# Hybrid decoder step: state-space mixer, windowed attention and product-key memory

A Trainium2 kernel in raw Bass, and a series of changes to it. Each change is traced through the code, then its result is given.

`schedule` lists the work as items, and `Plan` walks that list once, giving every PSUM job a bank, a count in `filled` (which `po` jobs do not raise), the engine and count that will drain it, and in `before` the drain that must precede a refill. The tensor engine fills banks behind `enter`, while the vector and scalar engines open them with `full` and release them with `drain`; score banks count on their own drain semaphore, `drained["S"]`. Constants sit in `small`, loaded by two DMAs on the scalar queue that meet at column `cut` and signal `tables_in` and `small_in`. The gpsimd queue gathers memory rows by index, and weights pass through the eight-slot ring `wring`. `xT` holds the transposed input and is overwritten tile by tile in `do_xt` before the query products of `do_wq` read it.

## The inputs

The reference program's inputs, by name, type and shape:

~~~text
x_prompt: float32 [1, 512, 1024]
x_sample: float32 [8, 8, 1024]
cache_k_win: float32 [1, 8, 128, 2, 64]
cache_v_win: float32 [1, 8, 128, 2, 64]
state_ssm_re: float32 [1, 8, 32, 64]
state_ssm_im: float32 [1, 8, 32, 64]
w_in: float32 [1, 1024, 3328]
b_in: float32 [1, 3328]
ssm_a_re: float32 [1, 32, 64]
ssm_a_im: float32 [1, 32, 64]
ssm_log_dt: float32 [1, 32]
ssm_b_re: float32 [1, 32, 64, 16]
ssm_b_im: float32 [1, 32, 64, 16]
ssm_c_re: float32 [1, 32, 16, 64]
ssm_c_im: float32 [1, 32, 16, 64]
ssm_d: float32 [1, 512]
w_glu: float32 [1, 512, 2048]
b_glu: float32 [1, 2048]
attn_sinks: float32 [1, 8]
w_attn_up: float32 [1, 512, 1024]
w_out: float32 [1, 1024, 1024]
ln1_g: float32 [1, 1024]
ln1_b: float32 [1, 1024]
peer_wq: float32 [1, 1024, 1024]
peer_k1: float32 [1, 8, 128, 64]
peer_k2: float32 [1, 8, 128, 64]
peer_u: float32 [1, 16384, 1024]
peer_v: float32 [1, 16384, 1024]
ln2_g: float32 [1, 1024]
ln2_b: float32 [1, 1024]
~~~

## The kernel

This version passes the check below. Parts that the changes do not touch are left out, as marked.

~~~python
import math
from contextlib import ExitStack
import numpy as np
import concourse.bass as bass
from concourse import mybir
F32, U32 = mybir.dt.float32, mybir.dt.uint32
ALU, ACT = mybir.AluOpType, mybir.ActivationFunctionType
AX = mybir.AxisListType.X
DM, SEQ, NSEQ, STEP, PAST = 1024, 512, 8, 8, 1024
SSM, G, GC, NS = 512, 32, 16, 64
NH, NKV, HD, WIN, ROPE = 8, 2, 64, 128, 16
HP = NH // NKV
NE, KEYS, TOPK, HALF = 16384, 128, 16, 64
TOK = NSEQ * STEP + SEQ
CH = TOK // STEP
GP = G // 2
KT = DM // 128
ALPHA, EPS, NEG = 2.0 ** 0.25, 1e-5, -1e30
TILES = [(0, 64)] + [(64 + 128 * j, 128) for j in range(4)]
GROUPS = [[1, 0], [2, 3, 4]]
GC0 = [(0, 192), (192, 384)]
CHUNKS = [(0, 24), (24, 48)]
ORDER = [1, 0, 2, 3, 4]
RING = 8
U_RING, V_RING = (4, 10), (5, 11)
V_LAG = 4
V_SHARE = {1: [2] * 7 + [5] * 9, 0: [5] * 2 + [3] * 4 + [1] * 2}
TOPS_AT = (10, 12, 14, 16, 18, 20, 22, 23, 24, 25)
DR = 8
CHK = 4
_SMALL = [("bu", 4), ("ident", 128), ("fold", 64), ("are", GP), ("aim", GP), ("ldt", GP), ("bb", 2 * GP * GC),
          ("cc", 2 * GP * GC), ("k12", NH * KEYS), ("maskp", 2 * WIN), ("masks", 2 * (WIN + 64)),
          ("rope", 5 * ROPE), ("h0", 2 * GP * NSEQ), ("bgs", 8), ("bga", 8), ("bglu", 16),
          ("sinkp", NH), ("sinks", NKV), ("dskip", G * GC), ("iota", TOPK), ("bqkv", 768)]
SM, _c = {}, 0
for _n, _w in _SMALL:
    SM[_n] = (_c, _c + _w)
    _c += _w
SMC = _c
def n_slots(t):
    return 64 if t == 0 else 128
def schedule():
    s = [("tables",), ("u",), ("ut",), ("uc",), ("qkv", 0), ("qkv", 1), ("turn", 0), ("turn", 1), ("wt",), ("k",), ("ws",),
         ("rec",), ("ss",), ("gates", 0, 0), ("gates", 0, 1), ("pvs",), ("s", 0, 0), ("gates", 0, 2), ("gates", 0, 3), ("pv", 0, 0),
         ("s", 0, 1), ("gates", 0, 4), ("gates", 0, 5), ("pv", 0, 1), ("gates", 0, 6), ("gates", 0, 7), ("y", 0, 0), ("y", 0, 1), ("ht", 0)]
    s += [("merge", 0, m) for m in range(8)]
    s += [("wo", 1), ("wo", 0), ("y", 1, 0), ("xt", 1), ("xt", 0)] + [("wq", 0, h) for h in range(4)] + [("sc", 1, 0)]
    s += [("y", 1, 1), ("ht", 1)] + [("wq", 0, h) for h in range(4, 8)]
    s += [("top", 1, h) for h in range(4)] + [("sc", 1, 1), ("choose", 1, 0)]
    first = [[("top", 1, h)] for h in range(4, 8)] + [[("choose", 1, 1)]]
    tops = [[("sc", 0, 0), ("top", 0, 0)]] + [[("top", 0, h)] for h in (1, 2, 3)] + [[("choose", 0, 0)], [("sc", 0, 1), ("top", 0, 4)]]
    tops += [[("top", 0, h)] for h in (5, 6, 7)] + [[("choose", 0, 1), ("fold",)]]
    mix = [[("qkv", 2)], [("qkv", 3)], [("qkv", 4)], [("turn", 2), ("turn", 3), ("turn", 4), ("s", 1, 0)]]
    parts = [(j, kv) for j in range(1, 4) for kv in range(2)]
    for n, (j, kv) in enumerate(parts):
        mix.append([("pv", j, kv)] + ([("s", *parts[n + 1])] if n + 1 < len(parts) else []))
    for m in range(8):
        mix += [[("gates", 1, m)], [("merge", 1, m)]]
    mix += [[("wo", 2)], [("wo", 3), ("xt", 2)], [("wo", 4), ("xt", 3)], [("xt", 4), ("wq", 1, 0)]]
    mix += [[("wq", 1, h)] for h in range(1, 8)]
    mix += [[("sc", 2, 0), ("sc", 2, 1), ("top", 2, 0)]] + [[("top", 2, h)] for h in (1, 2, 3)]
    mix += [[("choose", 2, 0)]] + [[("top", 2, h)] for h in range(4, 8)] + [[("choose", 2, 1)]]
    b = []
    for n, entry in enumerate(mix):
# ... lines 65 to 101 left out
def item_jobs(item):
# ... lines 103 to 137 left out
    if k == "sc":
        return [(("sc", a[0], side, a[1]), "S", []) for side in range(2)]
    if k == "last":
        return [(("po", a[0], hf), "D", []) for hf in range(2)]
    return []
class Plan:
    def __init__(self):
        self.items = schedule()
        self.filled, self.drained, self.before, self.bank = {}, {}, {}, {}
        self.passed, self.index, self.pieces, self.last_use = {}, {}, [], {}
        scores = self.items.index(("sc", ORDER[0], 0))
        scores_read = 0
        last, n, counts, turn, kinds = {}, 0, {"D": 0, "A": 0, "S": 0}, 0, {}
        for at, item in enumerate(self.items):
            kinds[item[0]] = kinds.get(item[0], 0) + 1
            self.index[item] = kinds[item[0]]
            for key, who, pieces in item_jobs(item):
                if key[0] == "po":
                    bank = 6 + key[2]
                elif key[0] == "sc":
                    bank = key[2] + (4 if key[3] == 0 or key[1] < 2 else 2)
                elif at < scores:
                    bank, turn = turn % 8, turn + 1
                else:
                    bank, turn = turn % 4, turn + 1
                n += key[0] != "po"
                counts[who] += 1
                self.filled[key], self.drained[key], self.bank[key] = n, (who, counts[who]), bank
                self.before[key] = last.get(bank)
                last[bank] = (who, counts[who])
                for p in pieces:
                    p = (int(p[0]), *p[1:]) if len(p) == 3 else (0, *p)
                    if p not in self.last_use:
                        self.pieces.append(p)
                    self.last_use[p] = key
            if item[0] == "top" and item[2] % 4 == 3:
                scores_read += 2
            self.passed[item] = (n, counts["D"], counts["A"], scores_read)
def hybrid_step(nc, io):
# ... lines 177 to 180 left out
    with ctx:
        def sb(name, shape, dt=F32):
            return ctx.enter_context(nc.sbuf_tensor(name, shape, dt))
        def sem(name):
            return ctx.enter_context(nc.semaphore(name))
# ... lines 186 to 189 left out
        R = sb("region", [128, 31944])
# ... lines 191 to 197 left out
        def s(name, *dims):
            a, b = SM[name]
            v = small[:, a:b]
            if len(dims) == 2:
                v = v.rearrange("p (a b) -> p a b", a=dims[0])
            if len(dims) == 3:
                v = v.rearrange("p (a b c) -> p a b c", a=dims[0], b=dims[1])
            return v
# ... lines 206 to 215 left out
        AB = view(0, 2, GP, STEP, GC)
        T1, T2 = view(4096, 8, 9, GC), view(4096 + 1152, 8, 9, GC)
        CA = view(6400, 2, GP, 9, GC)
# ... lines 219 to 224 left out
        U = view(25600, G, CH)
        H = view(27904, 2, GP, CH + 1)
# ... lines 227 to 242 left out
        def q2T(t, h):
            if t > 1:
                return q2B[:, h, rel(t):rel(t) + TILES[t][1]]
            return q2P0[:, h, :] if t else hgT[:, h // 2, 64 * (h % 2):64 * (h % 2) + 64]
# ... lines 247 to 265 left out
        bank = [ctx.enter_context(nc.psum_tensor(f"bank{i}", [128, 512], F32)) for i in range(8)]
# ... lines 267 to 296 left out
        def wait_item(eng, item):
            f, d, a, sc = plan.passed[item]
            eng.wait_ge(filled, f)
            eng.wait_ge(drained["D"], d)
            eng.wait_ge(drained["A"], a)
            if sc:
                eng.wait_ge(drained["S"], sc)
        def group(t):
            return int(t > 1)
        def rel(t):
            return TILES[t][0] - GC0[group(t)][0]
# ... lines 308 to 316 left out
            def __init__(self, beside_mixer, alone):
                self.place, self.nth, self.before, holds = [], [], [], {}
                for q in range(len(on_dve)):
                    p = q % beside_mixer if q < slot_base[2] else (q - slot_base[2]) % alone
                    self.before.append(holds.get(p))
                    self.nth.append(self.nth[holds[p]] + 1 if p in holds else 1)
                    self.place.append(p)
                    holds[p] = q
        u_at, v_at = Ring(*U_RING), Ring(*V_RING)
        def wait_v_used(eng, q):
            eng.wait_ge(v_used_d if on_dve[q] else v_used, by_dve[q] if on_dve[q] else by_pe[q])
        @block.sync
        def _(sp):
            xv = io["xT"].rearrange("(k p) n -> p k n", p=128)
            sp.dma_start(xT[:, :, 0:192], xv[:, :, 0:192]).then_inc(xT_in, 16)
            for i, p in enumerate(pieces):
# ... lines 333 to 336 left out
                if p == (1, "wo", 0):
                    wait_item(sp, ("sc", 0, 1))
                    for t in GROUPS[1]:
                        t0, tn = TILES[t]
# ... lines 341 to 343 left out
        def _(pool):
            nc.gpsimd.memset(Tm[:, :, :], 0.0).then_inc(toep_zero, 1)
            for c, o in (("ckn", "kws"), ("cvn", "vws")):
                pool.dma_start(io[o][:, 0:WIN - STEP, :], io[c][:, STEP:WIN, :]).then_inc(win_out, 16)
# ... lines 348 to 368 left out
            nc.gpsimd.tensor_copy(fin[:, :, :, 0], H[:, :, :, CH]).then_inc(pstep, 1)
            nc.gpsimd.tensor_tensor(st1, H[:, :, :, 0:NSEQ], a8[:, 0].unsqueeze(3).broadcast_to([128, 2, GP, NSEQ]), ALU.mult).then_inc(pstep, 1)
            nc.gpsimd.tensor_tensor(st2, H[:, 1::-1, :, 0:NSEQ], a8[:, 1].unsqueeze(3).broadcast_to([128, 2, GP, NSEQ]),
                                    ALU.mult).then_inc(pstep, 1)
# ... lines 373 to 382 left out
            pool.dma_start(ln1, io["lnp"].rearrange("p (a b) -> p a b", a=4)[:, 0:2, :]).then_inc(ln_in, 16)
            wait_item(pool, ("ht", 1))
            pool.dma_start(ln2, io["lnp"].rearrange("p (a b) -> p a b", a=4)[:, 2:4, :]).then_inc(ln2_in, 16)
            for n, t in enumerate(ORDER):
# ... lines 387 to 389 left out
                if t == 2:
                    wait_item(pool, ("wq", 1, 7))
                ind = idxf if t == 0 else idx[:, n % 2, :]
                def u_row(k):
                    q = base + k
                    if k == 0:
                        pool.wait_ge(idx_s, 2 * n + (2 if t == 0 else 1))
                    if k == 64:
                        pool.wait_ge(idx_s, 2 * n + 2)
                    if u_at.before[q] is not None:
                        pool.wait_ge(dots, u_at.before[q] + 1)
                    pool.indirect_dma_start(ring_u[u_at.place[q]], None, io["pu"],
                                            bass.IndirectOffsetOnAxis(ind[:, k:k + 1], 0)).then_inc(g_u[u_at.place[q]], 16)
                def v_row(k):
                    q = base + k
                    if v_at.before[q] is not None:
                        wait_v_used(pool, v_at.before[q])
                    pool.indirect_dma_start(ring_v[v_at.place[q]], None, io["pv"],
                                            bass.IndirectOffsetOnAxis(ind[:, k:k + 1], 0)).then_inc(g_v[v_at.place[q]], 16)
# ... lines 409 to 415 left out
        def _(pe):
            def enter(key):
                if plan.before[key]:
                    who, n = plan.before[key]
                    pe.wait_ge(drained[who], n)
                return bank[plan.bank[key]]
            def after(key):
                who, n = plan.drained[key]
                pe.wait_ge(drained[who], n)
            def arrived(*p):
                i = piece_no[p]
                pe.wait_ge(w_here[i % RING], 16 * (i // RING + 1))
                return wring[:, i % RING, :]
# ... lines 429 to 438 left out
            def do_ut():
                pe.wait_ge(small_in, 16)
                after(("u", 1, 3))
                for i in range(STEP):
                    b = enter(("ut", i))
                    for m in range(4):
                        last = tr(b[0:CH, 128 * m:128 * m + 128], uT[:, m, i::STEP], ident)
                    last.then_inc(filled, 1)
            def do_uc():
                after(("ut", 7))
                for i in range(8):
                    b = enter(("uc", i))
                    for g in range(4):
                        last = tr(b[:, CH * g:CH * g + CH], u_tok[0:CH, 4 * i + g, :, :].rearrange("p s c -> p (s c)"), ident[0:CH, 0:CH])
                    last.then_inc(filled, 1)
            def do_wt():
                pe.wait_ge(tables_ready, 1)
                for ri in range(2):
                    for i in range(4):
                        b = enter(("wt", ri, i))
                        for g in range(4):
                            last = tr(b[:, 128 * g:128 * g + 128], AB[:, ri, 4 * i + g, :, :].rearrange("p s c -> p (s c)"), ident)
                        last.then_inc(filled, 1)
            def do_k():
                for par in range(2):
                    rows = slice(64 * par, 64 * par + 64)
                    for i in range(4):
                        b = enter(("k", par, i))
                        for g in range(4):
                            for ri in range(2):
                                last = mm(b[0:GC, 128 * g:128 * g + 128], Bb[rows, ri, 4 * i + g, :],
                                          CA[rows, ri, 4 * i + g, 0:STEP, :].rearrange("p j c -> p (j c)"), start=ri == 0, stop=ri == 1)
                        last.then_inc(filled, 1)
            def do_ws():
                for j in (2, 3):
                    after(("wt", 1, j))
                after(("uc", 7))
                for ri in range(2):
                    for i in range(4):
                        b = enter(("ws", ri, i))
                        for g in range(4):
                            for par in range(2):
                                last = mm(b[64 * par:64 * par + 64, CH * g:CH * g + CH], Wm[:, ri, 4 * i + g, 64 * par:64 * par + 64],
                                          U[:, 2 * (4 * i + g) + par, :], start=True, stop=True)
                        last.then_inc(filled, 1)
            def do_y(part, par):
                c0, cn = CHUNKS[part]
                pe.wait_ge(toep_in, 16 * STEP)
                pe.wait_ge(later_states if part else states_ready, 1)
                rows = slice(64 * par, 64 * par + 64)
                for i in range(4):
                    b = enter(("y", part, par, i))
                    for g in range(4):
                        gp = 4 * i + g
                        o = b[0:cn, 128 * g:128 * g + 128]
                        mm(o, U[:, 2 * gp + par, c0:c0 + cn], Tm[:, 2 * gp + par, :], start=True, stop=False)
                        for ri in range(2):
                            last = mm(o, H[rows, ri, gp, c0:c0 + cn], CA[rows, ri, gp, 1:9, :].rearrange("p j c -> p (j c)"),
                                      start=False, stop=ri == 1)
                    last.then_inc(filled, 1)
            def do_ht(part):
                cn = CHUNKS[part][1]
                after(("y", part, 1, 3))
                for m in range(4):
                    for hf in range(2):
                        b = enter(("ht", part, m, hf))
                        for i in range(4):
                            last = tr(b[:, cn * i:cn * i + cn], y_tok[0:cn, 4 * hf + i, 8 * m:8 * m + 8, :].rearrange("p g c -> p (g c)"),
                                      ident[0:cn, 0:cn])
                        last.then_inc(filled, 1)
            def do_qkv(t):
                t0, tn = TILES[t]
                for what, n in (("q", 512), ("kv", 256)):
                    b = enter((what, t))
                    kp = 1024 // n
                    for k in range(KT):
                        w = arrived(group(t), what, k // kp).rearrange("p (k n) -> p k n", n=n)
                        last = mm(b[0:tn, 0:n], xT[:, k, t0:t0 + tn], w[:, k % kp, :], start=k == 0, stop=k == KT - 1)
                    last.then_inc(filled, 1)
            def do_turn(t):
# ... lines 519 to 538 left out
            def do_pvs():
                PT = PTg[0]
# ... lines 541 to 569 left out
            def do_pv(j, kv):
                P, PT = Pg[group(j + 1)], PTg[group(j + 1)]
# ... lines 572 to 595 left out
            def do_gates(g, m):
                rows_of("gs", g, m)
                rows_of("ga", g, m)
            def do_merge(g, m):
                if m == 0:
                    after(("o", 3 if g else 0, 1))
                    after(("ht", g, 3, 1))
                for what in ("gb", "gl", "up"):
                    rows_of(what, g, m)
# ... lines 605 to 622 left out
            def do_wq(g, h):
                c0, cn = GC0[g]
                after(("xt", GROUPS[g][-1], 1))
                b = enter(("wq", g, h))
                w = arrived(g, "wq", h).rearrange("p (k n) -> p k n", k=8)
                for k in range(KT):
                    last = mm(b[:, 0:cn], w[:, k, :], xT[:, k, c0:c0 + cn], start=k == 0, stop=k == KT - 1)
                last.then_inc(filled, 1)
# ... lines 631 to 663 left out
            def do_peer(t, c):
                if c:
                    weigh(t, c - 1)
            def do_last(t):
                weigh(t, n_slots(t) // CHK - 1)
# ... lines 669 to 675 left out
        def _(dve):
            V = nc.vector
            steps = [0]
            def step(ins):
                steps[0] += 1
                ins.then_inc(vstep, 1)
                dve.wait_ge(vstep, steps[0])
            def drain(key, ins):
                who, n = plan.drained[key]
                ins.then_inc(drained[who], 1)
                dve.wait_ge(drained[who], n)
            def full(key):
                dve.wait_ge(filled, plan.filled[key])
                return bank[plan.bank[key]]
            def cmul(out, x, y, t1, t2):
                n = x.shape[2]
                step(V.tensor_tensor(t1, x, y[:, 0:1, :].broadcast_to([128, 2, n]), ALU.mult))
                step(V.tensor_tensor(t2, x[:, 1::-1, :], y[:, 1:2, :].broadcast_to([128, 2, n]), ALU.mult))
                step(V.tensor_tensor(out[:, 0, :], t1[:, 0, :], t2[:, 0, :], ALU.subtract))
                step(V.tensor_tensor(out[:, 1, :], t1[:, 1, :], t2[:, 1, :], ALU.add))
            ta, tb, w, wk, T, E = (cx[:, i, :, :] for i in range(6))
            a_, num = cx[:, 6, :, :], cx[:, 8, :, :]
            def do_tables():
                dve.wait_ge(tables_in, 16)
                dve.wait_ge(astep, 1)
                step(V.tensor_copy(a_[:, 0, :], s("are")))
                step(V.tensor_copy(a_[:, 1, :], s("aim")))
                step(V.scalar_tensor_tensor(out=w, in0=a_, scalar=1.0 / 256, in1=cx[:, 7, 0:1, :].broadcast_to([128, 2, GP]),
                                            op0=ALU.mult, op1=ALU.mult))
                step(V.tensor_scalar(T, w, 1.0 / 8, None, ALU.mult))
                step(V.tensor_scalar(T[:, 0, :], T[:, 0, :], 1.0, None, ALU.add))
                for k in range(7, 0, -1):
                    step(V.tensor_scalar(wk, w, 1.0 / k, None, ALU.mult))
                    cmul(T, wk, T, ta, tb)
                    if k > 1:
                        step(V.tensor_scalar(T[:, 0, :], T[:, 0, :], 1.0, None, ALU.add))
                step(V.tensor_copy(E, T))
                for _ in range(8):
                    step(V.tensor_copy(wk, E))
                    step(V.tensor_scalar(wk[:, 0, :], wk[:, 0, :], 2.0, None, ALU.add))
                    cmul(E, wk, E, ta, tb)
                step(V.tensor_tensor(ta, a_, a_, ALU.mult))
# ... lines 718 to 725 left out
                def over_c(x):
                    return x.unsqueeze(2).broadcast_to([128, GP, GC])
# ... lines 728 to 742 left out
                def outer(out0, out1, x, powers, hf, n, sign):
                    g = slice(8 * hf, 8 * hf + 8)
                    t1, t2 = T1[:, :, 0:n, :], T2[:, :, 0:n, :]
                    X = [x[:, r, g, :].unsqueeze(2).broadcast_to([128, 8, n, GC]) for r in range(2)]
                    Q = [powers[r][:, g, :].unsqueeze(3).broadcast_to([128, 8, n, GC]) for r in range(2)]
                    step(V.tensor_tensor(t1, X[0], Q[0], ALU.mult))
                    step(V.tensor_tensor(t2, X[1], Q[1], ALU.mult))
                    step(V.tensor_tensor(out0[:, g], t1, t2, ALU.subtract))
                    step(V.tensor_tensor(t1, X[0], Q[1], ALU.mult))
                    step(V.tensor_tensor(t2, X[1], Q[0], ALU.mult))
                    if sign > 0:
                        step(V.tensor_tensor(out1[:, g], t1, t2, ALU.add))
                    else:
                        step(V.tensor_tensor(t1, t1, t2, ALU.add))
                        step(V.tensor_scalar(out1[:, g], t1, -1.0, None, ALU.mult))
                for hf in range(2):
                    outer(CA[:, 0], CA[:, 1], cc, [pw[:, r, :, :] for r in range(2)], hf, 9, -1)
                for hf in range(2):
                    outer(AB[:, 0], AB[:, 1], Bb, [pw[:, r, :, 7::-1] for r in range(2)], hf, 8, 1)
                dve.wait_ge(small_in, 16)
                step(V.tensor_copy(H[:, :, :, 0:NSEQ], s("h0", 2, GP, NSEQ)))
                V.memset(H[:, :, :, NSEQ:NSEQ + 1], 0.0).then_inc(tables_ready, 1)
                dve.wait_ge(tables_ready, 1)
            def do_wt():
                for ri in range(2):
                    for i in (1, 3):
                        b = full(("wt", ri, i))
                        drain(("wt", ri, i), V.tensor_copy(Wm[:, ri, 4 * i:4 * i + 4, :].rearrange("p g n -> p (g n)"), b[:, :]))
            def do_k():
                wait_item(dve, ("uc",))
                for par in range(2):
                    for i in (1, 3):
                        b = full(("k", par, i))
                        drain(("k", par, i), V.tensor_copy(Kt[0:GC, 8 * i + par:8 * i + par + 7:2, :, :].rearrange("p g j c -> p g (j c)"),
                                                           b[0:GC, :].rearrange("p (g n) -> p g n", g=4)))
                dve.wait_ge(drained["A"], plan.drained[("k", 1, 2)][1])
                step(V.tensor_tensor(eye_d[0:GC], s("dskip", G, GC)[0:GC], ident[0:GC, 0:GC].unsqueeze(1).broadcast_to([GC, G, GC]), ALU.mult))
                V.tensor_tensor(Kt[0:GC, :, 0, :], Kt[0:GC, :, 0, :], eye_d[0:GC], ALU.add).then_inc(kernel_ready, 1)
            def do_ws():
                for ri in range(2):
                    for i in (1, 3):
                        b = full(("ws", ri, i))
                        drain(("ws", ri, i), V.tensor_copy(Wst[:, ri, 4 * i:4 * i + 4, :].rearrange("p g n -> p (g n)"), b[:, 0:4 * CH]))
# ... lines 786 to 797 left out
            def do_qkv(t):
                tn, z = TILES[t][1], zt[t]
                if t == 2:
                    wait_item(dve, ("ht", 1))
                b = full(("q", t))
                drain(("q", t), V.tensor_tensor(z[0:tn, 0:512], b[0:tn, :], s("bqkv")[0:tn, 0:512], ALU.add))
# ... lines 804 to 815 left out
            def softmax(n, scores, sink, width, st):
# ... lines 817 to 819 left out
                step(V.tensor_tensor(ex, sink, mx, ALU.subtract))
                V.tensor_tensor(scores, scores, mx.unsqueeze(2).broadcast_to([128, width, st]), ALU.subtract).then_inc(scored, 1)
                dve.wait_ge(expd_s, n)
                step(V.tensor_reduce(sm, scores, AX, ALU.add))
                step(V.tensor_tensor(sm, sm, ex, ALU.add))
                step(V.reciprocal(rs, sm))
                V.tensor_tensor(scores, scores, rs.unsqueeze(2).broadcast_to([128, width, st]), ALU.mult).then_inc(probs, 1)
                dve.wait_ge(probs, n)
            masks, maskp = s("masks", 2, WIN + 64), s("maskp")
# ... lines 829 to 837 left out
            def do_pvs():
                b = full(("so",))
                for kv in range(2):
                    rows = slice(64 * kv, 64 * kv + 64)
                    ins = V.tensor_copy(oTg[0][rows, :, 0:64].rearrange("p h (b q) -> p b h q", q=8),
                                        b[rows, 0:256].rearrange("p (b h q) -> p b h q", b=8, h=4))
                    step(ins) if kv == 0 else drain(("so",), ins)
# ... lines 845 to 862 left out
            def do_pv(j, kv):
                t = j + 1
                c, rows = rel(t), slice(64 * kv, 64 * kv + 64)
                b = full(("o", j, kv))
                drain(("o", j, kv), V.tensor_copy(oTg[group(t)][rows, :, c:c + 128], b[rows, :].rearrange("p (h n) -> p h n", h=4)))
# ... lines 868 to 883 left out
            def layer_norm(out, r, tn, ln):
# ... lines 885 to 888 left out
                step(V.bn_aggr(mv, st))
                V.tensor_scalar(stat[0:tn, 78:79], mv[:, 1:2], EPS, None, ALU.add).then_inc(var_s, 1)
                dve.wait_ge(std_s, norms[0])
                step(V.reciprocal(stat[0:tn, 78:79], stat[0:tn, 79:80]))
# ... lines 893 to 895 left out
            def do_wo(t):
                tn = TILES[t][1]
                dve.wait_ge(x2_in if t > 1 else x_in, 16 * len(GROUPS[group(t)]))
                dve.wait_ge(ln_in, 16)
                for hf in range(2):
# ... lines 901 to 906 left out
            def do_wq(g, h):
                if g and h % 2:
                    b = full(("wq", g, h))
                    drain(("wq", g, h), V.tensor_copy(q2B[:, h, :], b[:, 0:GC0[g][1]]))
            def top_keys(t, h):
                tn = TILES[t][1]
                for side in range(2):
                    b = full(("sc", t, side, h // 4))
                    sc = b[0:tn, 128 * (h % 4):128 * (h % 4) + 128]
                    va, vb = v16[0:tn, side, h, 0:8], v16[0:tn, side, h, 8:16]
                    ia, ib = i16[0:tn, side, h, 0:8], i16[0:tn, side, h, 8:16]
                    rest = scr[0:tn, 0:128]
                    step(V.max(out=va, in_=sc))
                    step(V.max_index(out=ia, in_max=va, in_values=sc))
                    ins = V.match_replace(out=rest, in_to_replace=va, in_values=sc, imm_value=-3.0e38)
                    drain(("sc", t, side, h // 4), ins) if h % 4 == 3 else step(ins)
                    step(V.max(out=vb, in_=rest))
                    step(V.max_index(out=ib, in_max=vb, in_values=rest))
                cd = cand[0:tn].rearrange("p a b -> p (a b)")
                step(V.tensor_tensor(cand[0:tn], v16[0:tn, 0, h, :].unsqueeze(2).broadcast_to([tn, TOPK, TOPK]),
                                     v16[0:tn, 1, h, :].unsqueeze(1).broadcast_to([tn, TOPK, TOPK]), ALU.add))
                rest = scr[0:tn, 0:256]
                step(V.max(out=top[0:tn, h, 0:8], in_=cd))
                step(V.max_index(out=pos[0:tn, h, 0:8], in_max=top[0:tn, h, 0:8], in_values=cd))
                step(V.match_replace(out=rest, in_to_replace=top[0:tn, h, 0:8], in_values=cd, imm_value=-3.0e38))
                step(V.max(out=top[0:tn, h, 8:16], in_=rest))
                step(V.max_index(out=pos[0:tn, h, 8:16], in_max=top[0:tn, h, 8:16], in_values=rest))
            def do_choose(t, part):
                n, tn = ORDER.index(t), TILES[t][1]
                heads, half = slice(4 * part, 4 * part + 4), slice(64 * part, 64 * part + 64)
                gt = gts[0:tn, n % 2, half].rearrange("p (h k) -> p h k", h=NH // 2)
                p64 = pos[0:tn, heads].rearrange("p h k -> p (h k)")
                V.tensor_tensor(gt, top[0:tn, heads], top[0:tn, heads, 0:1].broadcast_to([tn, NH // 2, TOPK]), ALU.subtract).then_inc(sc_s, 1)
                step(V.tensor_scalar(pos2[0:tn, 0, half], p64, 4, None, ALU.logical_shift_right))
                step(V.tensor_scalar(pos2[0:tn, 1, half], p64, 15, None, ALU.bitwise_and))
                step(V.tensor_copy(posf[0:tn, :, half], pos2[0:tn, :, half]))
                step(V.tensor_copy(i16f[0:tn, :, heads], i16[0:tn, :, heads]))
                for side in range(2):
                    of_heads = eq[0:tn].rearrange("p (h k) a -> p h k a", h=NH // 2)
                    step(V.tensor_tensor(eq[0:tn], posf[0:tn, side, half].unsqueeze(2).broadcast_to([tn, 64, TOPK]),
                                         s("iota")[0:tn].unsqueeze(1).broadcast_to([tn, 64, TOPK]), ALU.is_equal))
                    step(V.tensor_tensor(of_heads, of_heads, i16f[0:tn, side, heads].unsqueeze(2).broadcast_to(
                                         [tn, NH // 2, TOPK, TOPK]), ALU.mult))
                    step(V.tensor_reduce(ef[0:tn, side, half], eq[0:tn], AX, ALU.add))
                step(V.scalar_tensor_tensor(out=ef[0:tn, 0, half], in0=ef[0:tn, 0, half], scalar=float(KEYS), in1=ef[0:tn, 1, half],
                                            op0=ALU.mult, op1=ALU.add))
                step(V.tensor_copy(idx[0:tn, n % 2, half], ef[0:tn, 0, half]))
                dve.wait_ge(sce_s, 2 * n + part + 1)
                sm, rs = stat[0:tn, 20:24], stat[0:tn, 28:32]
                step(V.tensor_reduce(sm, gt, AX, ALU.add))
                step(V.reciprocal(rs, sm))
                V.tensor_tensor(gt, gt, rs.unsqueeze(2).broadcast_to([tn, NH // 2, TOPK]), ALU.mult).then_inc(idx_s, 1)
                dve.wait_ge(idx_s, 2 * n + part + 1)
            def do_top(t, h):
                top_keys(t, h)
            done = [0]
            def gated(t, c):
                n = ORDER.index(t)
                gt = gtf if t == 0 else gts[:, n % 2, :]
                done[0] += 1
                dve.wait_ge(act_s, done[0])
                k = slice(CHK * c, CHK * c + CHK)
                V.tensor_tensor(aact[:, n % 2, k], hact[:, n % 2, k], gt[:, k], ALU.mult).then_inc(a_s, 1)
            def add_row(t, k):
                n, q = ORDER.index(t), slot_base[t] + k
# ... lines 972 to 975 left out
                if not any(on_dve[slot_base[t]:q]):
                    if n:
                        dve.wait_ge(v_used, by_pe[slot_base[t] - 1] + 1)
                    V.tensor_scalar(acc, ring_v[v_at.place[q]], aact[:, n % 2, k:k + 1], None, ALU.mult).then_inc(v_used_d, 1)
                else:
                    dve.wait_ge(v_used_d, by_dve[q] - 1)
# ... lines 982 to 996 left out
            def do_last(t):
                gated(t, n_slots(t) // CHK - 1)
                for k in range(n_slots(t) - CHK, n_slots(t)):
                    add_row(t, k)
# ... lines 1001 to 1016 left out
        def _(act):
            S = nc.scalar
            steps = [0]
            def step(ins):
                steps[0] += 1
                ins.then_inc(astep, 1)
                act.wait_ge(astep, steps[0])
            def drain(key, ins):
                who, n = plan.drained[key]
                ins.then_inc(drained["A"], 1)
                act.wait_ge(drained["A"], n)
            def full(key):
                act.wait_ge(filled, plan.filled[key])
                return bank[plan.bank[key]]
            def copy(out, in_):
                return S.activation(out, in_, ACT.Copy)
            def do_tables():
                cut = SM["cc"][1]
                act.dma_start(small[:, 0:cut], io["small"][:, 0:cut]).then_inc(tables_in, 16)
                act.dma_start(small[:, cut:SMC], io["small"][:, cut:SMC]).then_inc(small_in, 16)
                act.wait_ge(tables_in, 16)
                step(S.activation(cx[:, 7, 0, :], s("ldt"), ACT.Exp))
            def do_u():
                for c, (c0, cn) in enumerate(GC0):
                    for m in range(4):
                        b = full(("u", c, m))
                        drain(("u", c, m), S.activation(uT[:, m, c0:c0 + cn], b[:, 0:cn], ACT.Identity, bias=s("bu")[:, m:m + 1]))
            def do_ut():
                act.wait_ge(small_in, 16)
                for i in range(8):
                    b = full(("ut", i))
                    drain(("ut", i), copy(u_tok[0:CH, :, i, :], b[0:CH, :].rearrange("p (g c) -> p g c", c=GC)))
            def do_uc():
                for i in range(8):
                    b = full(("uc", i))
                    drain(("uc", i), copy(U[:, 4 * i:4 * i + 4, :].rearrange("p g n -> p (g n)"), b[:, 0:4 * CH]))
            def do_wt():
                for ri in range(2):
                    for i in (0, 2):
                        b = full(("wt", ri, i))
                        drain(("wt", ri, i), copy(Wm[:, ri, 4 * i:4 * i + 4, :].rearrange("p g n -> p (g n)"), b[:, :]))
            def do_k():
                for par in range(2):
                    for i in (0, 2):
                        b = full(("k", par, i))
                        drain(("k", par, i), copy(Kt[0:GC, 8 * i + par:8 * i + par + 7:2, :, :].rearrange("p g j c -> p g (j c)"),
                                                  b[0:GC, :].rearrange("p (g n) -> p g n", g=4)))
            def do_ws():
                for ri in range(2):
                    for i in (0, 2):
                        b = full(("ws", ri, i))
                        drain(("ws", ri, i), copy(Wst[:, ri, 4 * i:4 * i + 4, :].rearrange("p g n -> p (g n)"), b[:, 0:4 * CH]))
            def do_y(part, par):
                cn = CHUNKS[part][1]
                if part == 0:
                    act.wait_ge(toep_in, 16 * STEP)
                else:
                    act.wait_ge(filled, plan.filled[("ht", 0, 3, 1)])
                for i in range(4):
                    b = full(("y", part, par, i))
                    drain(("y", part, par, i), S.activation(y_tok[0:cn, :, 8 * i + par:8 * i + par + 7:2, :].rearrange("p j g c -> p g j c"),
                                                            b[0:cn, :].rearrange("p (g j c) -> p g j c", g=4, j=STEP), ACT.Gelu))
            def do_ht(part):
                c0, cn = CHUNKS[part]
                if part == 0:
                    wait_item(act, ("pv", 0, 1))
                    act.wait_ge(kv_out, 32)
                hg_view = hgT[:, :, :].rearrange("p m (n t) -> p m t n", t=STEP)
                for m in range(4):
                    for hf in range(2):
                        b = full(("ht", part, m, hf))
                        drain(("ht", part, m, hf), copy(hg_view[:, m, 4 * hf:4 * hf + 4, c0:c0 + cn],
                                                        b[:, 0:4 * cn].rearrange("p (t n) -> p t n", t=4)))
# ... lines 1090 to 1108 left out
            def exponentials(n, scores, width):
                act.wait_ge(scored, n)
                step(S.activation(stat[:, 8:8 + width], stat[:, 8:8 + width], ACT.Exp))
                S.activation(scores, scores, ACT.Exp).then_inc(expd_s, 1)
            def do_ss():
                exponentials(1, Psm, 4)
            def do_pvs():
                PT = PTg[0]
                b = full(("spc",))
                drain(("spc",), copy(PT[:, 0].rearrange("p a b -> p (a b)"), b[:, :]))
                b = full(("spn",))
                drain(("spn",), copy(PT[0:64, 1].rearrange("p a b -> p (a b)"), b[0:64, :]))
            def do_s(j, kv):
                exponentials(1 + plan.index[("s", j, kv)], Pg[group(j + 1)], 4)
            def do_pv(j, kv):
                n, PT = plan.items.index(("pv", j, kv)), PTg[group(j + 1)]
                act.wait_ge(filled, max(plan.filled[k] for k in (("so",), *[("o", *i[1:]) for i in plan.items[:n] if i[0] == "pv"])))
                for i in range(2):
                    b = full(("pt", j, kv, i))
                    drain(("pt", j, kv, i), copy(PT[:, i].rearrange("p a b -> p (a b)"), b[:, :]))
# ... lines 1129 to 1148 left out
            def deviation(tn):
                norms[0] += 1
                act.wait_ge(var_s, norms[0])
                S.activation(stat[0:tn, 79:80], stat[0:tn, 78:79], ACT.Sqrt).then_inc(std_s, 1)
            def do_wo(t):
                deviation(TILES[t][1])
            def do_xt(t):
                t0, tn = TILES[t]
                for hf in range(2):
                    b = full(("xt", t, hf))
                    drain(("xt", t, hf), copy(xT[:, 4 * hf:4 * hf + 4, t0:t0 + tn], b[:, :].rearrange("p (k n) -> p k n", k=4)[:, :, 0:tn]))
            def do_wq(g, h):
                if h % 2 == 0 or g == 0:
                    if h == 0:
                        wait_item(act, ("wo", GROUPS[g][-1]))
                    b = full(("wq", g, h))
                    if g == 0:
                        step(copy(q2T(0, h), b[:, 0:64]))
                    drain(("wq", g, h), copy(q2B[:, h, :] if g else q2T(1, h), b[:, 0:GC0[g][1]] if g else b[:, 64:192]))
            def do_choose(t, part):
                n, tn = ORDER.index(t), TILES[t][1]
                half = slice(64 * part, 64 * part + 64)
                act.wait_ge(sc_s, 2 * n + part + 1)
                S.activation(gts[0:tn, n % 2, half], gts[0:tn, n % 2, half], ACT.Exp).then_inc(sce_s, 1)
            def do_fold():
                n = ORDER.index(0)
                act.wait_ge(idx_s, 2 * n + 2)
                act.dma_start(idxf[0:64, :], idx[0:64, n % 2, 0:64]).then_inc(fold_in, 16)
                act.dma_start(idxf[64:128, :], idx[0:64, n % 2, 64:128]).then_inc(fold_in, 16)
                act.dma_start(gtf[0:64, :], gts[0:64, n % 2, 0:64]).then_inc(fold_in, 16)
                act.dma_start(gtf[64:128, :], gts[0:64, n % 2, 64:128]).then_inc(fold_in, 16)
                act.dma_start(x1[0][64:128, :], x1[0][0:64, :]).then_inc(fold_in, 16)
            done = [0]
# ... lines 1182 to 1196 left out
            def do_peer(t, c):
                n, base = ORDER.index(t), slot_base[t]
                act.wait_ge(dots, base + CHK * c + CHK)
                k = slice(CHK * c, CHK * c + CHK)
                S.activation(hact[:, n % 2, k], hdot[:, n % 2, k], ACT.Gelu).then_inc(act_s, 1)
            def do_before(t, c):
                if c:
                    diagonals(t, c - 1)
            def do_last(t):
                diagonals(t, n_slots(t) // CHK - 1)
            def do_final(t):
                t0, tn = TILES[t]
                deviation(tn)
                act.wait_ge(y_s, ORDER.index(t) + 1)
                act.dma_start(io["y"][t0:t0 + tn, :], x1[t][0:tn, :]).then_inc(y_out, 16)
# ... lines 1212 to 1222 left out
def packed_inputs(I):
# ... lines 1224 to 1242 left out
    def pairs(a):
        a = a.reshape(GP, 2, NS, *a.shape[2:])
        return np.moveaxis(a, 0, 2).reshape(128, GP, *a.shape[3:])
    freqs = np.float32(500000.0) ** (-np.arange(0, ROPE, 2, dtype=np.float32) / np.float32(ROPE))
    pos = np.concatenate([np.tile(PAST + np.arange(STEP), NSEQ), np.arange(SEQ)]).astype(np.float32)
# ... lines 1248 to 1267 left out
    parts = {
        "ident": np.eye(128, dtype=np.float32), "fold": np.tile(np.eye(64, dtype=np.float32), (2, 1)),
# ... lines 1270 to 1286 left out
OUTS = {"y": (TOK, DM), "kwp": (WIN, 128), "vwp": (WIN, 128), "kws": (NSEQ, WIN, 128), "vws": (NSEQ, WIN, 128),
        "ssm": (128, 2 * GP * (1 + NSEQ))}
def kernel(**inputs):
# ... lines 1290 to 1293 left out
    for name, a in packed_inputs(inputs).items():
        arrays["in_" + name] = a
        io[name] = nc.dram_tensor("in_" + name, a.shape, mybir.dt.from_np(a.dtype), kind="ExternalInput").ap()
    for name, shape in OUTS.items():
        io[name] = nc.dram_tensor("out_" + name, shape, F32, kind="ExternalOutput").ap()
# ... lines 1299 to 1306 left out
~~~

## The check

Each version is built for the chip and then run in the instruction-level simulator with its race detector on. The run must end, and the outputs must be finite and agree with the reference within bounds. A version can fail by a data race (a PSUM bank conflict among them), a semaphore race, a deadlock, NaN or inf, wrong values, a read of memory that it has not written, or a refusal by the build. The simulator fills memory that was never written with NaN and refuses most reads of bytes that still belong to an earlier tile.

## Change 1, to the kernel above

~~~diff
--- before.py
+++ after.py
@@ -485,17 +485,18 @@
                 c0, cn = CHUNKS[part]
                 pe.wait_ge(toep_in, 16 * STEP)
                 pe.wait_ge(later_states if part else states_ready, 1)
-                rows = slice(64 * par, 64 * par + 64)
-                for i in range(4):
-                    b = enter(("y", part, par, i))
-                    for g in range(4):
-                        gp = 4 * i + g
-                        o = b[0:cn, 128 * g:128 * g + 128]
-                        mm(o, U[:, 2 * gp + par, c0:c0 + cn], Tm[:, 2 * gp + par, :], start=True, stop=False)
-                        for ri in range(2):
-                            last = mm(o, H[rows, ri, gp, c0:c0 + cn], CA[rows, ri, gp, 1:9, :].rearrange("p j c -> p (j c)"),
-                                      start=False, stop=ri == 1)
-                    last.then_inc(filled, 1)
+                for par in range(2):
+                    rows = slice(64 * par, 64 * par + 64)
+                    for i in range(4):
+                        b = enter(("y", part, par, i))
+                        for g in range(4):
+                            gp = 4 * i + g
+                            o = b[0:cn, 128 * g:128 * g + 128]
+                            mm(o, U[:, 2 * gp + par, c0:c0 + cn], Tm[:, 2 * gp + par, :], start=True, stop=False)
+                            for ri in range(2):
+                                last = mm(o, H[rows, ri, gp, c0:c0 + cn], CA[rows, ri, gp, 1:9, :].rearrange("p j c -> p (j c)"),
+                                          start=False, stop=ri == 1)
+                        last.then_inc(filled, 1)
             def do_ht(part):
                 cn = CHUNKS[part][1]
                 after(("y", part, 1, 3))
@@ -696,7 +697,7 @@
             ta, tb, w, wk, T, E = (cx[:, i, :, :] for i in range(6))
             a_, num = cx[:, 6, :, :], cx[:, 8, :, :]
             def do_tables():
-                dve.wait_ge(tables_in, 16)
+                dve.wait_ge(small_in, 16)
                 dve.wait_ge(astep, 1)
                 step(V.tensor_copy(a_[:, 0, :], s("are")))
                 step(V.tensor_copy(a_[:, 1, :], s("aim")))
~~~

The change makes `do_y` loop over both values of `par` inside each call, and makes the vector engine's `do_tables` open with a wait on `small_in` instead of `tables_in`. Two things are to be checked: whether the increments of `filled` made by `do_y` match what `Plan` counts for each `("y", part, par)` item, and whether the columns of `small` that `do_tables` reads have landed when it reads them.

`schedule` lists `("y", 0, 0)` and then `("y", 0, 1)`, and the scalar engine's `do_y` opens and drains four banks for each. The new tensor-engine `do_y` fills eight per call. The first call alone supplies the eight increments that both items need. The second call starts again at `enter(("y", 0, 0, 0))`, where `plan.before` names the job that held this bank before the first fill, a count already reached.

Under `turn % 8` the eight `y` jobs take eight different banks, so the `par` 1 waits of the first call also name older jobs. No wait covers the Gelu that reads `b[0:cn, :]` for that key. The refill's first matmul and that read meet in one bank on the same 24 partitions, which the Trainium skill's PSUM page calls a collision. The eight surplus increments of `filled` are a second fault, but they begin only when this refill's group ends.

`are` and `aim` are columns 196 to 227, below `cut` at 1268. `astep` reaches 1 only after the scalar engine's `act.wait_ge(tables_in, 16)`, so they have landed.

Verdict: it fails with a data race.

Result: the version failed with a data race.

~~~text
PsumBankConflict: PSUM bank conflict (core 0): PE WRITE(bank1) and the earlier Activation READ(bank1) both use PSUM bank 1, partitions 0-31, and nothing orders them: the earlier instruction is Activation instruction #74 and engine PE is only synchronized with Activation instructions through #73. Two engines may not access one 2048-byte PSUM bank within the same 32-partition quadrant at the same time, reads included and whether or not their bytes overlap (here partitions 0-23 on Activation and 0-23 on PE): the bank is one single-ported RAM per partition and the hardware does not arbitrate. On trn2 the NEFF runs to completion and NRT reports TRAINIUM_NC_ERROR_TYPE_PSUM_COLLISION (NRT_EXEC_COMPLETED_WITH_ERR, code 1004), a colliding read can return corrupted data and a colliding Activation or DVE write is mostly dropped; measured for every pairing of a PE write, an Activation read or write and a DVE read or write in one block, clean across quadrants and across banks. Order the two with a semaphore wait, or put them on different banks. (neuron-cc's scheduler fences such pairs, in a pass concourse does not run; Tile serializes the accesses to each PSUM bank.)
[cut]
~~~

## Change 2, to the kernel above

~~~diff
--- before.py
+++ after.py
@@ -759,7 +759,6 @@
                     outer(CA[:, 0], CA[:, 1], cc, [pw[:, r, :, :] for r in range(2)], hf, 9, -1)
                 for hf in range(2):
                     outer(AB[:, 0], AB[:, 1], Bb, [pw[:, r, :, 7::-1] for r in range(2)], hf, 8, 1)
-                dve.wait_ge(small_in, 16)
                 step(V.tensor_copy(H[:, :, :, 0:NSEQ], s("h0", 2, GP, NSEQ)))
                 V.memset(H[:, :, :, NSEQ:NSEQ + 1], 0.0).then_inc(tables_ready, 1)
                 dve.wait_ge(tables_ready, 1)
@@ -933,30 +932,32 @@
                 step(V.max_index(out=pos[0:tn, h, 8:16], in_max=top[0:tn, h, 8:16], in_values=rest))
             def do_choose(t, part):
                 n, tn = ORDER.index(t), TILES[t][1]
-                heads, half = slice(4 * part, 4 * part + 4), slice(64 * part, 64 * part + 64)
-                gt = gts[0:tn, n % 2, half].rearrange("p (h k) -> p h k", h=NH // 2)
-                p64 = pos[0:tn, heads].rearrange("p h k -> p (h k)")
-                V.tensor_tensor(gt, top[0:tn, heads], top[0:tn, heads, 0:1].broadcast_to([tn, NH // 2, TOPK]), ALU.subtract).then_inc(sc_s, 1)
-                step(V.tensor_scalar(pos2[0:tn, 0, half], p64, 4, None, ALU.logical_shift_right))
-                step(V.tensor_scalar(pos2[0:tn, 1, half], p64, 15, None, ALU.bitwise_and))
-                step(V.tensor_copy(posf[0:tn, :, half], pos2[0:tn, :, half]))
-                step(V.tensor_copy(i16f[0:tn, :, heads], i16[0:tn, :, heads]))
-                for side in range(2):
-                    of_heads = eq[0:tn].rearrange("p (h k) a -> p h k a", h=NH // 2)
-                    step(V.tensor_tensor(eq[0:tn], posf[0:tn, side, half].unsqueeze(2).broadcast_to([tn, 64, TOPK]),
-                                         s("iota")[0:tn].unsqueeze(1).broadcast_to([tn, 64, TOPK]), ALU.is_equal))
-                    step(V.tensor_tensor(of_heads, of_heads, i16f[0:tn, side, heads].unsqueeze(2).broadcast_to(
-                                         [tn, NH // 2, TOPK, TOPK]), ALU.mult))
-                    step(V.tensor_reduce(ef[0:tn, side, half], eq[0:tn], AX, ALU.add))
-                step(V.scalar_tensor_tensor(out=ef[0:tn, 0, half], in0=ef[0:tn, 0, half], scalar=float(KEYS), in1=ef[0:tn, 1, half],
+                gt = gts[0:tn, n % 2, :].rearrange("p (h k) -> p h k", h=NH)
+                if part == 0:
+                    V.tensor_tensor(gt, top[0:tn], top[0:tn, :, 0:1].broadcast_to([tn, NH, TOPK]), ALU.subtract).then_inc(sc_s, 1)
+                    step(V.tensor_scalar(pos2[0:tn, 0, :], pos[0:tn].rearrange("p h k -> p (h k)"), 4, None, ALU.logical_shift_right))
+                    step(V.tensor_scalar(pos2[0:tn, 1, :], pos[0:tn].rearrange("p h k -> p (h k)"), 15, None, ALU.bitwise_and))
+                    step(V.tensor_copy(posf[0:tn], pos2[0:tn]))
+                    step(V.tensor_copy(i16f[0:tn], i16[0:tn]))
+                if part < 2:
+                    for side in range(2):
+                        half = slice(64 * part, 64 * part + 64)
+                        heads = eq[0:tn].rearrange("p (h k) a -> p h k a", h=NH // 2)
+                        step(V.tensor_tensor(eq[0:tn], posf[0:tn, side, half].unsqueeze(2).broadcast_to([tn, 64, TOPK]),
+                                             s("iota")[0:tn].unsqueeze(1).broadcast_to([tn, 64, TOPK]), ALU.is_equal))
+                        step(V.tensor_tensor(heads, heads, i16f[0:tn, side, 4 * part:4 * part + 4].unsqueeze(2).broadcast_to(
+                                             [tn, NH // 2, TOPK, TOPK]), ALU.mult))
+                        step(V.tensor_reduce(ef[0:tn, side, half], eq[0:tn], AX, ALU.add))
+                    return
+                step(V.scalar_tensor_tensor(out=ef[0:tn, 0, :], in0=ef[0:tn, 0, :], scalar=float(KEYS), in1=ef[0:tn, 1, :],
                                             op0=ALU.mult, op1=ALU.add))
-                step(V.tensor_copy(idx[0:tn, n % 2, half], ef[0:tn, 0, half]))
-                dve.wait_ge(sce_s, 2 * n + part + 1)
-                sm, rs = stat[0:tn, 20:24], stat[0:tn, 28:32]
+                step(V.tensor_copy(idx[0:tn, n % 2, :], ef[0:tn, 0, :]))
+                dve.wait_ge(sce_s, n + 1)
+                sm, rs = stat[0:tn, 20:28], stat[0:tn, 28:36]
                 step(V.tensor_reduce(sm, gt, AX, ALU.add))
                 step(V.reciprocal(rs, sm))
-                V.tensor_tensor(gt, gt, rs.unsqueeze(2).broadcast_to([tn, NH // 2, TOPK]), ALU.mult).then_inc(idx_s, 1)
-                dve.wait_ge(idx_s, 2 * n + part + 1)
+                V.tensor_tensor(gt, gt, rs.unsqueeze(2).broadcast_to([tn, NH, TOPK]), ALU.mult).then_inc(idx_s, 1)
+                dve.wait_ge(idx_s, n + 1)
             def do_top(t, h):
                 top_keys(t, h)
             done = [0]
~~~

The change drops the `small_in` wait before `do_tables` copies `h0` into `H`, and rewrites the vector engine's `do_choose` around whole-tile steps and a third part. Two things are to be checked: whether the `h0` columns of `small` have landed when that copy runs, and whether the scheduled `choose` parts produce the `sc_s`, `sce_s` and `idx_s` counts that every engine waits for.

The widths in `_SMALL` put `cut`, the end of `cc`, at column 1268, and `h0` at columns 3012 to 3267. The scalar engine loads `small[:, 0:cut]` with `tables_in` and `small[:, cut:SMC]` with `small_in`, so `h0` arrives with the second DMA. The deleted line was the vector engine's wait on `small_in` directly ahead of the copy into `H`. The other waits printed at the start of `do_tables` are `tables_in` and `astep`. The latter is raised by the Exp over `ldt`, which the scalar engine issues after waiting on `tables_in` alone. The Trainium skill's DMA page orders two DMAs by nothing but their completion counts, so the copy can read `h0` before it has landed.

The `choose` items printed in `schedule` carry part 0 or 1, and for both the new code returns before the line that raises `idx_s`. The gpsimd queue's first `u_row` waits for `idx_s` at 1. That is a second fault, but `("choose", 1, 0)` comes long after `("tables",)`, the first item, so the unordered read of `small` is met first.

Verdict: it fails with a data race.

Result: the version failed with a data race.

~~~text
RaceCondition: Single-core race (core 0)
READ(small) without proper synchronization with prior op WRITE(small) that updates small_in to 16, but this READ only waited on small_in >= 0. The prior op is SDMA packets on HWDGE queue of Activation (qActDynamicHW) engines 0,1,2,3,4,5,6,7,8,9,10,11,12,13,14,15 (#1 on engine 0).
Prior Instruction I-14104 : ACT DMACopy out=[dt.float32@small_set+1268:[[4606, 128], [1, 3338]]] in=[dt.float32@in_small_set+1268:[[4606, 128], [1, 3338]]] queue=qActDynamicHW mode=Copy oob_is_err=True cce_op=AluOpType.bypass single_packet=False ant_dge_precooked=True  update:S[small_in]+=16
Current Instruction I-9867 : DVE TensorCopy wait:S[vector_step]>=171 out=[dt.float32@region_set+27904:[[31944, 128], [73, 32], [1, 8]]] in=[dt.float32@small_set+3012:[[4606, 128], [1, 256]]]  update:S[vector_step]++1
~~~

## Change 3, to the kernel above

~~~diff
--- before.py
+++ after.py
@@ -1042,7 +1042,6 @@
                         b = full(("u", c, m))
                         drain(("u", c, m), S.activation(uT[:, m, c0:c0 + cn], b[:, 0:cn], ACT.Identity, bias=s("bu")[:, m:m + 1]))
             def do_ut():
-                act.wait_ge(small_in, 16)
                 for i in range(8):
                     b = full(("ut", i))
                     drain(("ut", i), copy(u_tok[0:CH, :, i, :], b[0:CH, :].rearrange("p (g c) -> p g c", c=GC)))
~~~

The change removes the scalar engine's own wait on `small_in` at the start of `do_ut`. Two things are to be checked: whether the copies into `u_tok` still follow the arrival of `ident` through the tensor engine's `small_in` wait and `filled`, and whether every later scalar-engine read of `small` beyond `cut` is still ordered after the second DMA.

`ident` is columns 4 to 131 of `small`, below `cut` at 1268, so it comes with the first DMA. The tensor engine's `do_ut` waits for `small_in` and then for `after(("u", 1, 3))`. The scalar engine makes that drain after its own `act.wait_ge(tables_in, 16)` in `do_tables`, so the transposes find `ident` in place. The copies into `u_tok` read only `b[0:CH, :]` and use no column of `small`. Each stands behind `full(("ut", i))`, which waits for the matching `filled` increment.

Before `ut` the scalar engine reads `ldt` at columns 228 to 243 and `bu` at columns 0 to 3, both in the first DMA and both after `tables_in`. At `full(("ut", 0))` it needs one more `filled` increment than the eight jobs of `u` give. The tensor engine can supply it only after `pe.wait_ge(small_in, 16)`. The scalar queue therefore passes its first `ut` bank only once the second DMA has landed, and every read beyond `cut` in a later item follows that point.

Verdict: it passes the check.

Result: the version passed the check.
